# A change to a kernel

A Trainium2 kernel in Tile. Each change is traced through the code before it is run; then its result is given, and at the end why.

## The inputs

From the reference program:

~~~python
D_MODEL = 1024
BATCH = 1
SEQ = 512
DEPTH = 1
N_MEM = 256
D_MIX = D_MODEL
D_HGRN = D_MIX // 2
D_POOL = D_MIX - D_HGRN
HGRN_HEADS = 4
HGRN_HEAD_DIM = D_HGRN // HGRN_HEADS
CHUNK = 64
POOL_WINDOWS = (2, 4, 8, 16)
POOL_GROUPS = len(POOL_WINDOWS)
POOL_GROUP_DIM = D_POOL // POOL_GROUPS
D_IN_PROJ = 4 * D_HGRN + D_POOL
D_FF = ((8 * D_MODEL // 3 + 255) // 256) * 256
XA_HEADS = 4
XA_HEAD_DIM = D_MODEL // XA_HEADS
ALPHA = (2.0 * DEPTH) ** 0.25
BETA = (8.0 * DEPTH) ** -0.25
LN_EPS = 1e-5
RMS_EPS = 1e-6
kernel_name = "hymba_hgrn2_pool_macaron_deepnorm"
_drawn_inputs = setup_inputs
def setup_inputs(seed: int = 0) -> dict:
    key = jax.random.key(seed)
    ks = jax.random.split(key, 26)
    L = DEPTH
    nrm = lambda k, shape, scale: jax.random.normal(k, shape, jnp.float32) * scale
    return {
        "x": nrm(ks[0], (BATCH, SEQ, D_MODEL), 1.0),
        "mem": nrm(ks[1], (BATCH, N_MEM, D_MODEL), 1.0),
        "w_ffn1_in": nrm(ks[2], (L, D_MODEL, 2 * D_FF), D_MODEL ** -0.5),
        "w_ffn1_out": nrm(ks[3], (L, D_FF, D_MODEL), BETA * D_FF ** -0.5),
        "ln1_g": 1.0 + nrm(ks[4], (L, D_MODEL), 0.02),
        "ln1_b": nrm(ks[5], (L, D_MODEL), 0.02),
        "w_mix_in": nrm(ks[6], (L, D_MODEL, D_IN_PROJ), D_MODEL ** -0.5),
        "hgrn_lb": nrm(ks[7], (L + 1, D_HGRN), 0.5),
        "hgrn_gnorm": 1.0 + nrm(ks[8], (L, HGRN_HEAD_DIM), 0.02),
        "pool_w": nrm(ks[9], (L, POOL_GROUPS, POOL_GROUP_DIM, POOL_GROUP_DIM), POOL_GROUP_DIM ** -0.5),
        "pool_scale": 1.0 + nrm(ks[10], (L, D_POOL), 0.1),
        "w_mix_out": nrm(ks[11], (L, D_MIX, D_MODEL), BETA * D_MIX ** -0.5),
        "ln2_g": 1.0 + nrm(ks[12], (L, D_MODEL), 0.02),
        "ln2_b": nrm(ks[13], (L, D_MODEL), 0.02),
        "xa_wq": nrm(ks[14], (L, D_MODEL, D_MODEL), D_MODEL ** -0.5),
        "xa_wk": nrm(ks[15], (L, D_MODEL, D_MODEL), D_MODEL ** -0.5),
        "xa_wv": nrm(ks[16], (L, D_MODEL, D_MODEL), BETA * D_MODEL ** -0.5),
        "xa_wo": nrm(ks[17], (L, D_MODEL, D_MODEL), BETA * D_MODEL ** -0.5),
        "ln3_g": 1.0 + nrm(ks[18], (L, D_MODEL), 0.02),
        "ln3_b": nrm(ks[19], (L, D_MODEL), 0.02),
        "w_ffn2_in": nrm(ks[20], (L, D_MODEL, 2 * D_FF), D_MODEL ** -0.5),
        "w_ffn2_out": nrm(ks[21], (L, D_FF, D_MODEL), BETA * D_FF ** -0.5),
        "ln4_g": 1.0 + nrm(ks[22], (L, D_MODEL), 0.02),
        "ln4_b": nrm(ks[23], (L, D_MODEL), 0.02),
    }
def setup_inputs(seed=0):
    import zlib
    import numpy as np
    out = dict(_drawn_inputs(seed))
    spreads = {}
    factors = {'ln1_g': 2.789,
     'hgrn_lb': 5.199,
     'hgrn_gnorm': 22.901,
     'ln2_g': 2.862,
     'ln2_b': 2.712,
     'ln3_g': 2.884,
     'ln3_b': 2.806,
     'ln4_g': 7.951,
     'ln4_b': 8.21,
     'pool_scale': 3.48}
    for name, (base, spread) in spreads.items():
        noise = np.random.default_rng([zlib.crc32(name.encode()), seed]).standard_normal(out[name].shape)
        drawn = base * np.exp(spread * noise) if base else spread * noise
        out[name] = __import__('jax').numpy.asarray(drawn.astype(out[name].dtype))
    for name, factor in factors.items():
        out[name] = (out[name] * factor).astype(out[name].dtype)
    return out
~~~

## The kernel

This version passes the check below.

~~~python
from contextlib import ExitStack
import numpy as np
import concourse.bass as bass
import concourse.tile as tile
from concourse import mybir
from concourse._compat import with_exitstack
F32 = mybir.dt.float32
F32R = mybir.dt.float32r
I32 = mybir.dt.int32
AF = mybir.ActivationFunctionType
ALU = mybir.AluOpType
AX = mybir.AxisListType
P = 128
S = 512
D = 1024
KT = D // P
NT = S // P
FF = 2816
FT = FF // P
H = 4
NMEM = 256
LEVELS = [1, 2, 4, 8, 16, 32, 64]
ALPHA = 2.0 ** 0.25
LN_EPS = 1e-5
RMS_EPS = 1e-6
XA_SCALE = 1.0 / 16.0
@with_exitstack
def layer_kernel(ctx: ExitStack, tc: tile.TileContext, a, out):
    nc = tc.nc
    const = ctx.enter_context(tc.tile_pool(name="const", bufs=1))
    big = ctx.enter_context(tc.tile_pool(name="big", bufs=13))
    wp = ctx.enter_context(tc.tile_pool(name="wp", bufs=4))
    res = ctx.enter_context(tc.tile_pool(name="res", bufs=1))
    sm = ctx.enter_context(tc.tile_pool(name="sm", bufs=6))
    st = ctx.enter_context(tc.tile_pool(name="st", bufs=4))
    scr = ctx.enter_context(tc.tile_pool(name="scr", bufs=1, space=bass.MemoryType.DRAM))
    psum = ctx.enter_context(tc.tile_pool(name="psum", bufs=6, space=bass.MemoryType.PSUM))
    def b8(shape, dt, name):
        return big.tile(shape, dt, tag="b8", name=name)
    def mm_ps(name):
        return psum.tile([P, 512], F32, tag="mm", name=name)
    def tr_ps(name):
        return psum.tile([P, 512], F32, tag="tr", name=name, bufs=2)
    def mm3(o, lh, ll, rh, rl, first, last):
        nc.tensor.matmul(o, lh, rh, start=first, stop=False)
        nc.tensor.matmul(o, lh, rl, start=False, stop=False)
        nc.tensor.matmul(o, ll, rh, start=False, stop=last)
    def q4(shape, name):
        return wp.tile(shape, F32R, tag="q", name=name, bufs=7)
    def raw4(shape, name):
        return wp.tile(shape, F32, tag="raw", name=name, bufs=7)
    def split(src, hi, lo):
        nc.scalar.copy(out=hi, in_=src)
        nc.vector.tensor_tensor(out=lo, in0=src, in1=hi.bitcast(F32), op=ALU.subtract)
    last = [None]
    def wblock(src, name, stay=False):
        raw = raw4([P, 1024], f"raw_{name}")
        last[0] = nc.sync.dma_start(raw, src).ins
        if stay:
            both = b8([P, 2, 1024], F32R, f"ws_{name}")
            hi, lo = both[:, 0, :], both[:, 1, :]
        else:
            hi, lo = q4([P, 1024], f"whi_{name}"), q4([P, 1024], f"wlo_{name}")
        split(raw, hi, lo)
        return hi, lo
    def quarter(name):
        return b8([P, 4, 2, 256], F32R, name)
    def parts(T):
        return [(T[:, k, 0, :], T[:, k, 1, :]) for k in range(4)]
    xt = [b8([P, 2, 2, S], F32R, f"xT{q}") for q in range(4)]
    xf = [b8([P, 4, S], F32, f"xf{i}") for i in range(2)]
    zero = const.tile([P, P], F32, name="zero")
    nc.vector.memset(zero, 0.0)
    idle = tr_ps("idle")
    for i in range(9):
        nc.tensor.matmul(idle[:, :P], zero, zero, start=True, stop=True)
    ps0 = [mm_ps(f"first{i}") for i in range(4)]
    for k in range(KT):
        x = xf[k // 4][:, k % 4, :]
        nc.sync.dma_start(x, a["xT"][k])
        raw = raw4([P, 512], f"rawx{k}")
        nc.sync.dma_start(raw, a["first"][k])
        q = q4([P, 2, 512], f"qx{k}")
        xh, xl = xt[k // 2][:, k % 2, 0, :], xt[k // 2][:, k % 2, 1, :]
        split(x, xh, xl)
        split(raw, q[:, 0, :], q[:, 1, :])
        for i in range(4):
            wsl = slice(i * P, (i + 1) * P)
            mm3(ps0[i], q[:, 0, wsl], q[:, 1, wsl], xh, xl, k == 0, k == KT - 1)
    first = [(ps0[0], ps0[1]), (ps0[2], ps0[3])]
    lo_, hi_ = slice(0, 256), slice(256, 512)
    def quarters_of(xT):
        if len(xT) == 4:
            return {"b11": parts(xT[0]), "b21": parts(xT[2]), "b22": parts(xT[3])}
        return {n: [(x[:, sl], y[:, sl]) for x, y in xT[k0:k0 + 4]]
                for n, k0, sl in (("b11", 0, lo_), ("b21", 4, lo_), ("b22", 4, hi_))}
    def add_sums(xq, todo):
        T = {}
        for n, o, x, y, sl in todo:
            nc.vector.tensor_tensor(out=o, in0=x, in1=y, op=ALU.add)
            if n not in T:
                T[n] = quarter(f"x{n}")
                xq[n] = parts(T[n])
            split(o, T[n][:, :, 0, sl], T[n][:, :, 1, sl])
    xT = [(xt[k // 2][:, k % 2, 0, :], xt[k // 2][:, k % 2, 1, :]) for k in range(KT)]
    def sums_first():
        xs = [b8([P, 2, 4, 256], F32, f"xs{i}") for i in range(2)]
        t1, t2, t3, t4 = xs[0][:, 0], xs[0][:, 1], xs[1][:, 0], xs[1][:, 1]
        return [("t1", t1, xf[0][:, :, lo_], xf[0][:, :, hi_], lo_), ("t2", t2, t1, xf[1][:, :, hi_], lo_),
                ("t3", t3, xf[0][:, :, hi_], xf[1][:, :, hi_], lo_), ("t4", t4, t2, xf[1][:, :, lo_], lo_)]
    def sums_tiles(ys):
        todo = []
        for u in range(2):
            p, q, r, s = (ys[i][:, u, k:k + 4, :] for i in range(2) for k in (0, 4))
            sl = slice(u * P, (u + 1) * P)
            todo.append([("t1", p, p, r, sl), ("t2", p, p, s, sl), ("t3", r, r, s, sl), ("t4", p, p, q, sl)])
        return [x for pair in zip(*todo) for x in pair]
    ident = const.tile([P, P], F32, name="ident")
    nc.sync.dma_start(ident, a["ident"])
    mhalf = const.tile([P, 4], F32, name="mhalf")
    nc.vector.memset(mhalf, -0.5)
    h = [res.tile([P, D], F32, name=f"h{t}") for t in range(NT)]
    def ln_bcast(g, b):
        G, B = raw4([P, D], "G"), raw4([P, D], "B")
        nc.sync.dma_start(G, g.partition_broadcast(P))
        nc.sync.dma_start(B, b.partition_broadcast(P))
        return G, B
    def ln_tile(t, stats, GB, eps):
        G, B = GB
        mv = st.tile([P, 2], F32, tag="mv", name="mv")
        nc.vector.bn_aggr(mv, stats)
        ve = st.tile([P, 1], F32, tag="ve", name="ve")
        nc.vector.tensor_scalar(ve, mv[:, 1:2], eps, None, op0=ALU.add)
        rstd = st.tile([P, 1], F32, tag="rstd", name="rstd")
        nc.gpsimd.tensor_tensor(out=rstd, in0=ve, in1=mhalf[:, 0:1], op=ALU.pow)
        for hf in range(2):
            sl = slice(hf * 512, hf * 512 + 512)
            nc.vector.scalar_tensor_tensor(
                out=h[t][:, sl], in0=h[t][:, sl], scalar=mv[:, 0:1], in1=G[:, sl],
                op0=ALU.subtract, op1=ALU.mult)
            nc.vector.scalar_tensor_tensor(
                out=h[t][:, sl], in0=h[t][:, sl], scalar=rstd, in1=B[:, sl],
                op0=ALU.mult, op1=ALU.add)
    def transpose_h(t, tiles, ys=None):
        if ys is not None:
            if t % 2 == 0:
                ys.append(b8([P, 2, KT, P], F32, f"y{t // 2}"))
        for hf in range(2):
            ps = tr_ps(f"trh{t}{hf}")
            for j in range(4):
                k = hf * 4 + j
                nc.tensor.transpose(ps[:, j * P:(j + 1) * P], h[t][:, k * P:(k + 1) * P], ident)
            pv = ps.rearrange("p (a b n) -> p a b n", a=2, b=2)
            if ys is None:
                for q in range(2):
                    T = tiles[hf * 2 + q]
                    tsl = slice(t * P, (t + 1) * P)
                    split(pv[:, q], T[:, :, 0, tsl], T[:, :, 1, tsl])
            else:
                T = tiles[hf * 2 + t // 2]
                tsl = slice(t % 2 * P, (t % 2 + 1) * P)
                split(ps.rearrange("p (k n) -> p k n", k=4), T[:, :, 0, tsl], T[:, :, 1, tsl])
                nc.scalar.copy(out=ys[t // 2][:, t % 2, hf * 4:hf * 4 + 4, :], in_=ps.rearrange("p (k n) -> p k n", k=4))
    def out_gemm(wsrc, nkt, act, alpha, g, b, eps, name, final=False, order=None, stay=4, ys=None, pre=None):
        nb = nkt // 2
        order = list(range(nb)) if order is None else order
        tiles = None
        stats = [st.tile([P, 2, 6], F32, tag=f"stats{t}", name=f"stats{t}", bufs=1) for t in range(NT)]
        for hf in range(2):
            ps = [None] * NT
            head = nb - (2 if hf == 0 else stay)
            def part(t, i, w):
                if ps[t] is None:
                    ps[t] = mm_ps(f"{name}ps{hf}{t}")
                hi, lo = w
                for j in range(2):
                    ah, al = act(order[i] * 2 + j)
                    tsl = slice(t * P, (t + 1) * P)
                    wh, wl = hi[:, j * 512:(j + 1) * 512], lo[:, j * 512:(j + 1) * 512]
                    nc.tensor.matmul(ps[t], ah[:, tsl], wh, start=i == 0 and j == 0, stop=False)
                    nc.tensor.matmul(ps[t], ah[:, tsl], wl, start=False, stop=False)
                    nc.tensor.matmul(ps[t], al[:, tsl], wh, start=False, stop=i == nb - 1 and j == 1)
            for i in range(head):
                w = wblock(wsrc[hf, order[i]], f"{name}{hf}_{i}")
                for t in range(NT):
                    part(t, i, w)
            ws = [wblock(wsrc[hf, order[i]], f"{name}{hf}_{i}", stay=hf == 1 and i < head + 3) for i in range(head, nb)]
            if hf == 1:
                GB = ln_bcast(g, b)
                if pre is not None:
                    pre()
            for t in range(NT):
                for i, w in enumerate(ws):
                    part(t, head + i, w)
                sl = slice(hf * 512, hf * 512 + 512)
                nc.vector.scalar_tensor_tensor(
                    out=h[t][:, sl], in0=h[t][:, sl], scalar=float(alpha), in1=ps[t],
                    op0=ALU.mult, op1=ALU.add)
                nc.vector.bn_stats(stats[t][:, hf, :], h[t][:, sl])
                if hf == 1:
                    ln_tile(t, stats[t], GB, eps)
                    if final:
                        for q in range(2):
                            nc.sync.dma_start(out[t * P:(t + 1) * P, q * 512:(q + 1) * 512], h[t][:, q * 512:(q + 1) * 512])
                    else:
                        if t == 0:
                            tiles = [quarter(f"{name}T{q}") if ys is not None else b8([P, 2, 2, S], F32R, f"{name}T{q}")
                                     for q in range(4)]
                        transpose_h(t, tiles, ys)
        if final:
            return None
        if ys is not None:
            return tiles
        return [(tiles[k // 2][:, k % 2, 0, :], tiles[k // 2][:, k % 2, 1, :]) for k in range(KT)]
    class Sums:
        def __init__(self, wsrc, name):
            self.w, self.name, self.T = wsrc, name, {}
            self.copies = [(p, b) for b in range(4) for p in ("t1", "t3", "t2", "t4")]
            self.adds = list(self.copies)
        def copy(self, behind, of=("t1", "t3", "t2", "t4"), engine=None):
            todo = [c for c in self.copies if c[0] in of]
            if todo:
                p, b = todo[0]
                self.copies.remove(todo[0])
                T = self.T[p, b] = scr.tile([P, 1024], F32, name=f"{self.name}{p}{b}")
                with tc.issue_after(behind):
                    (engine or nc.sync).dma_start(T, self.w[p in ("t3", "t2"), b + 4 * (p in ("t2", "t4"))])
        def add(self, behind):
            if self.adds and self.adds[0] in self.T:
                p, b = self.adds.pop(0)
                x = {"t1": lambda: self.w[1, b], "t3": lambda: self.w[1, b + 4],
                     "t2": lambda: self.T["t1", b], "t4": lambda: self.T["t2", b]}[p]()
                with tc.issue_after(behind):
                    nc.gpsimd.dma_start(self.T[p, b], x, accum_op=ALU.add, max_dma_last_dim=8192)
        def step(self, q):
            seen = st.tile([P, 1], F32, tag="seen", name="seen")
            ins = nc.gpsimd.tensor_tensor(out=seen, in0=q[:, 0, 0:1].bitcast(F32), in1=mhalf[:, 0:1], op=ALU.mult).ins
            for _ in range(2):
                self.add(ins)
            for _ in range(2):
                self.copy(ins, engine=nc.gpsimd)
    def strassen_gemm(wsrc, gt, S_, alpha, g, b, eps, name, final, pre):
        tiles = None
        stats = [st.tile([P, 2, 6], F32, tag=f"stats{t}", name=f"stats{t}", bufs=1) for t in range(NT)]
        lo, hi = slice(0, 256), slice(256, 512)
        quarter_ = {"a11": [gt[0][:, :, lo], gt[1][:, :, lo]], "a12": [gt[2][:, :, lo], gt[3][:, :, lo]],
                    "a21": [gt[0][:, :, hi], gt[1][:, :, hi]], "a22": [gt[2][:, :, hi], gt[3][:, :, hi]]}
        def left(p):
            T = []
            for i in range(2):
                t = b8([P, 4, 2, 256], F32R, f"{name}{p}{i}")
                split(quarter_[p][i], t[:, :, 0, :], t[:, :, 1, :])
                T.append(t)
            return T
        def combine(o, x, y, op):
            for i in range(2):
                nc.vector.tensor_tensor(out=quarter_[o][i], in0=quarter_[x][i], in1=quarter_[y][i], op=op)
        def right(p):
            direct = {"b11": (0, 0), "b21": (0, 4), "b22": (1, 4)}
            for i in range(4):
                src = wsrc[direct[p][0], direct[p][1] + i] if p in direct else S_.T[p, i]
                yield wblock(src, f"{name}{p}{i}")
        def product(T, p, ps, opens, ends):
            for i, (wh, wl) in enumerate(right(p)):
                for j in range(2):
                    k = 2 * i + j
                    csl = slice(j * 512, (j + 1) * 512)
                    for t in range(2):
                        tsl = slice(t * P, (t + 1) * P)
                        ah, al = T[k // 4][:, k % 4, 0, tsl], T[k // 4][:, k % 4, 1, tsl]
                        for n, (x, y) in enumerate(((ah, wh), (ah, wl), (al, wh))):
                            nc.tensor.matmul(ps[t], x, y[:, csl], start=opens and k == 0 and n == 0,
                                             stop=ends and k == 7 and n == 2, skip_group_check=True)
        def add(t, hf, ps, scale, op=ALU.add):
            sl = slice(hf * 512, hf * 512 + 512)
            if scale:
                nc.vector.scalar_tensor_tensor(out=h[t][:, sl], in0=h[t][:, sl], scalar=float(alpha), in1=ps,
                                               op0=ALU.mult, op1=op)
            else:
                nc.vector.tensor_tensor(out=h[t][:, sl], in0=h[t][:, sl], in1=ps, op=op)
        u, v, w = ([mm_ps(f"{name}{n}{t}") for t in range(2)] for n in "uvw")
        L = left("a11")
        quarter_["s1"] = [x for x in [b8([P, 2, 4, 256], F32, f"{name}s1")] for x in (x[:, 0], x[:, 1])]
        product(L, "b11", u, True, False)
        combine("s1", "a21", "a22", ALU.subtract)
        L = left("s1")
        for t in range(2):
            add(t, 0, u[t], True)
        product(L, "t1", v, True, False)
        combine("a21", "a11", "a21", ALU.subtract)
        combine("a11", "s1", "a11", ALU.subtract)
        L = left("a11")
        for t in range(2):
            add(2 + t, 1, v[t], True)
        product(L, "t2", u, False, False)
        L = left("a12")
        for t in range(2):
            add(t, 1, u[t], True, ALU.subtract)
        product(L, "b21", w, True, False)
        combine("a12", "a12", "a11", ALU.add)
        L = left("a21")
        gs = {}
        for k in range(16, FT, 2):
            T = gs[k // 2] = b8([P, 2, 2, S], F32R, f"{name}gs{k // 2}")
            split(gt[k // 4][:, k % 4:k % 4 + 2, :], T[:, :, 0, :], T[:, :, 1, :])
        product(L, "t3", u, False, False)
        L = left("a12")
        for t in range(2):
            add(2 + t, 1, u[t], False, ALU.subtract)
        product(L, "b22", v, False, False)
        L = left("a22")
        product(L, "t4", u, False, False)
        ws = [[wblock(wsrc[hf, kb], f"{name}{hf}_{kb}", stay=hf == 0 or kb < 10) for kb in range(8, FT // 2)]
              for hf in range(2)]
        GB = ln_bcast(g, b)
        if pre is not None:
            pre()
        for t in range(NT):
            tsl = slice(t * P, (t + 1) * P)
            for hf in range(2):
                if t < 2:
                    ps = (w, v)[hf][t]
                else:
                    ps = u[t - 2] if hf == 0 else mm_ps(f"{name}x{t}")
                for i, (wh, wl) in enumerate(ws[hf]):
                    for j in range(2):
                        csl = slice(j * 512, (j + 1) * 512)
                        ah, al = gs[8 + i][:, j, 0, tsl], gs[8 + i][:, j, 1, tsl]
                        for n, (x, y) in enumerate(((ah, wh), (ah, wl), (al, wh))):
                            nc.tensor.matmul(ps, x, y[:, csl], start=t >= 2 and hf == 1 and i == 0 and j == 0 and n == 0,
                                             stop=i == 2 and j == 1 and n == 2, skip_group_check=True)
                add(t, hf, ps, t >= 2 and hf == 0)
                nc.vector.bn_stats(stats[t][:, hf, :], h[t][:, hf * 512:hf * 512 + 512])
            ln_tile(t, stats[t], GB, eps)
            if final:
                for q in range(2):
                    nc.sync.dma_start(out[t * P:(t + 1) * P, q * 512:(q + 1) * 512], h[t][:, q * 512:(q + 1) * 512])
            else:
                if t == 0:
                    tiles = [b8([P, 2, 2, S], F32R, f"{name}T{q}") for q in range(4)]
                transpose_h(t, tiles)
        if final:
            return None
        return [(tiles[k // 2][:, k % 2, 0, :], tiles[k // 2][:, k % 2, 1, :]) for k in range(KT)]
    def proj_T(w, X, n=S, name="pj"):
        hi, lo = w
        ps = mm_ps(name)
        for k in range(KT):
            wsl = slice(k * P, (k + 1) * P)
            mm3(ps[:, :n], hi[:, wsl], lo[:, wsl], X[k][0], X[k][1], k == 0, k == KT - 1)
        return ps[:, :n]
    def proj_T2(ws, X, name, halves=False):
        pss = [mm_ps(f"{name}{i}") for i in range(len(ws))]
        for th in range(2):
            tsl = slice(th * 256, (th + 1) * 256)
            for (hi, lo), ps in zip(ws, pss):
                for k in range(KT):
                    wsl = slice(k * P, (k + 1) * P)
                    xh, xl = X[k][th] if halves else (x[:, tsl] for x in X[k])
                    mm3(ps[:, tsl], hi[:, wsl], lo[:, wsl], xh, xl, k == 0, k == KT - 1)
        return pss
    RIGHT = {"a11": "b11", "a12": "b21", "s1": "t1", "s2": "t2", "s3": "t3", "s4": "b22", "a22": "t4"}
    BANK = {"a11": "u", "s2": "u", "s3": "u", "a22": "u", "s1": "v", "s4": "v", "a12": "w"}
    def ffn(win, wout, xT, todo, g, b, name, final, first=None, lead=2, pre=None, ws0=None, sums_out=None, spare=None):
        gt = [b8([P, 4, S], F32, f"{name}g{q}") for q in range(-(-FT // 4))]
        raws, s1s, pairs, quads, ps, sg, c22 = {}, {}, {}, {}, {}, {}, {}
        X = quarters_of(xT)
        def place(j, u):
            n = len(raws)
            if spare is not None and n < 33 and n % 11 in (2, 5, 8, 10):
                return h[(2, 5, 8, 10).index(n % 11)]
            if spare is None and (j - 2) % 4 == 3:
                if j not in pairs:
                    pairs[j] = b8([P, 2, 1024], F32, f"{name}raw{j}")
                return pairs[j][:, u, :]
            return raw4([P, 1024], f"raw_{name}{'gu'[u]}{j}")
        def load(j, u):
            if (j, u) not in raws:
                raws[j, u] = place(j, u)
                nc.sync.dma_start(raws[j, u], win[u * FT + j])
        def quad(j, p):
            if (j, p) not in quads:
                load(j, 0)
                if p not in ("a11", "a12"):
                    load(j, 1)
                    sums(j)
                src = {"a11": lambda: raws[j, 0][:, :512], "a12": lambda: raws[j, 0][:, 512:],
                       "a22": lambda: raws[j, 1][:, 512:], "s1": lambda: s1s[j], "s2": lambda: raws[j, 0][:, :512],
                       "s3": lambda: raws[j, 1][:, :512], "s4": lambda: raws[j, 0][:, 512:]}[p]()
                q = q4([P, 2, 512], f"q{name}{p}_{j}")
                split(src, q[:, 0, :], q[:, 1, :])
                quads[j, p] = q
            return quads[j, p]
        def sums(j):
            if j in s1s:
                return
            s1 = s1s[j] = sm.tile([P, 512], F32, tag="s1", name=f"{name}s1_{j}", bufs=2)
            a11, a12 = raws[j, 0][:, :512], raws[j, 0][:, 512:]
            a21, a22 = raws[j, 1][:, :512], raws[j, 1][:, 512:]
            nc.vector.tensor_tensor(out=s1, in0=a21, in1=a22, op=ALU.subtract)
            nc.vector.tensor_tensor(out=a21, in0=a11, in1=a21, op=ALU.subtract)
            nc.vector.tensor_tensor(out=a11, in0=s1, in1=a11, op=ALU.subtract)
            nc.vector.tensor_tensor(out=a12, in0=a12, in1=a11, op=ALU.add)
        lo, hi = slice(0, 256), slice(256, 512)
        def glu_half(j, sl, up):
            nc.vector.tensor_tensor(out=gt[j // 4][:, j % 4, sl], in0=sg[j][:, sl], in1=up, op=ALU.mult)
        def product(j, p):
            q = quad(j, p)
            bank = BANK[p]
            opens = p in ("a11", "s1", "a12")
            if opens:
                ps[j, bank] = (tr_ps if bank == "w" else mm_ps)(f"{name}{bank}")[:, :256]
            o, x = ps[j, bank], X[RIGHT[p]]
            ends = p in ("a22", "s4", "a12")
            for k in range(4):
                wsl = slice(k * P, (k + 1) * P)
                for n, (w, r) in enumerate(((0, 0), (0, 1), (1, 0))):
                    nc.tensor.matmul(o, q[:, w, wsl], x[k][r], start=opens and k == 0 and n == 0,
                                     stop=ends and k == 3 and n == 2, skip_group_check=True)
            u, v = ps.get((j, "u")), ps.get((j, "v"))
            if p == "a12":
                sg[j] = sm.tile([P, S], F32, tag="sg", name=f"{name}sg")
                nc.scalar.copy(out=sg[j][:, lo], in_=ps[j, "w"])
            elif p == "a11":
                nc.vector.tensor_tensor(out=sg[j][:, lo], in0=sg[j][:, lo], in1=u, op=ALU.add)
            elif p == "s1":
                c22[j] = sm.tile([P, 256], F32, tag="c22", name=f"{name}c22", bufs=4)
                nc.scalar.copy(out=c22[j], in_=v)
            elif p == "s4":
                nc.scalar.copy(out=sg[j][:, hi], in_=v)
            elif p == "s2":
                nc.vector.tensor_tensor(out=sg[j][:, hi], in0=sg[j][:, hi], in1=u, op=ALU.subtract)
                nc.scalar.activation(sg[j], sg[j], AF.Silu)
            elif p == "s3":
                nc.vector.tensor_tensor(out=c22[j], in0=c22[j], in1=u, op=ALU.subtract)
                glu_half(j, hi, c22[j])
            elif p == "a22":
                glu_half(j, lo, u)
        if first is None:
            first = []
            for j in range(2):
                ws = ws0 if j == 0 else [wblock(win[j + u * FT], f"{name}{'gu'[u]}{j}") for u in range(2)]
                first.append(proj_T2(ws, [[parts(xT[2 * (k // 4) + th])[k % 4] for th in range(2)] for k in range(KT)],
                                     f"{name}p", True))
        for j, (pg, pu) in enumerate(first):
            sg[j] = sm.tile([P, S], F32, tag="sg", name=f"{name}sg")
            nc.scalar.activation(sg[j], pg, AF.Silu)
            glu_half(j, slice(0, S), pu)
        order = list(range(len(first), FT))
        begun, ended = [], []
        def begin(most):
            if len(begun) < len(order) and len(begun) - len(ended) < most:
                j = order[len(begun)]
                begun.append(j)
                product(j, "a12")
                product(j, "a11")
        for j in order[:lead]:
            begin(lead)
        add_sums(X, todo())
        for gi in range(0, len(order), 2):
            two = order[gi:gi + 2]
            for j in two:
                product(j, "s1")
            for j in order[max(gi - 2, 0):gi]:
                product(j, "a22")
                ended.append(j)
            for p in ("s4", "s2"):
                for j in two:
                    product(j, p)
            begin(4)
            for j in two:
                product(j, "s3")
            begin(4)
            if len(begun) >= 4:
                sums_out.step(quads[begun[-1], "a11"])
        if not final:
            for t in range(NT):
                nc.sync.dma_start(h[t], a["x"][t * P:(t + 1) * P, :])
        for j in order[-2:]:
            product(j, "a22")
        return strassen_gemm(wout, gt, sums_out, 2.0 * ALPHA, g, b, 4.0 * LN_EPS, name, final, pre)
    FQ, FF_, FG, FV = 0, 4, 8, 12
    wf = []
    X1 = ffn(a["w1in"], a["w1out"], xT, sums_first, a["ln1_g"], a["ln1_b"], "f1", False, first=first, spare=h, sums_out=Sums(a["w1out"], "f1"),
             pre=lambda: wf.extend(wblock(a["wmix"][FF_ + hd], f"wf{hd}") for hd in range(2)))
    masks = const.tile([P, len(LEVELS), 64], F32, name="masks")
    nc.sync.dma_start(masks, a["masks"])
    masks = masks.bitcast(I32)
    identu = ident.bitcast(I32)
    recip = const.tile([P, 16], F32, name="recip")
    nc.sync.dma_start(recip, a["recip"].partition_broadcast(P))
    hlb = const.tile([P, 2, H], F32, name="hlb")
    nc.sync.dma_start(hlb, a["hgrn_lb"])
    gn = const.tile([P, 1], F32, name="gn")
    nc.sync.dma_start(gn, a["gnorm"])
    psc = const.tile([P, 4], F32, name="psc")
    nc.sync.dma_start(psc, a["pool_scale"])
    pw = const.tile([P, 4, P], F32, name="pw")
    lmx = const.tile([P, H], F32, name="lmx")
    nc.vector.tensor_tensor(out=lmx, in0=hlb[:, 0, :], in1=hlb[:, 1, :], op=ALU.max)
    le = const.tile([P, 2, H], F32, name="le")
    for r in range(2):
        nc.vector.tensor_tensor(out=le[:, r, :], in0=hlb[:, r, :], in1=lmx, op=ALU.subtract)
    nc.scalar.activation(le, le, AF.Exp)
    lsum = const.tile([P, H], F32, name="lsum")
    nc.vector.tensor_tensor(out=lsum, in0=le[:, 0, :], in1=le[:, 1, :], op=ALU.add)
    nc.vector.reciprocal(lsum, lsum)
    lb = const.tile([P, H], F32, name="lb")
    nc.vector.tensor_tensor(out=lb, in0=le[:, 0, :], in1=lsum, op=ALU.mult)
    oml = const.tile([P, H], F32, name="oml")
    nc.vector.tensor_scalar(oml, lb, -1.0, 1.0, op0=ALU.mult, op1=ALU.add)
    nc.sync.dma_start(pw, a["pool_w"])
    QP = b8([P, H, S], F32, "QP")
    KR = b8([P, H, S], F32, "KR")
    T0 = b8([P, H * S], F32, "T0")
    pf01 = proj_T2(wf, X1, "pf")
    for hd in range(H):
        pf = pf01[hd] if hd < 2 else proj_T(wblock(a["wmix"][FF_ + hd], f"wf{hd}"), X1, name="pf")
        sl = slice(hd * S, (hd + 1) * S)
        nc.scalar.activation(T0[:, sl], pf, AF.Sigmoid)
        nc.vector.tensor_scalar(T0[:, sl], T0[:, sl], oml[:, hd:hd + 1], lb[:, hd:hd + 1],
                                op0=ALU.mult, op1=ALU.add)
        nc.vector.tensor_scalar(KR[:, hd, :], T0[:, sl], -1.0, 1.0, op0=ALU.mult, op1=ALU.add)
    for hd in range(H):
        pq = proj_T(wblock(a["wmix"][FQ + hd], f"wq{hd}"), X1, name="pq")
        nc.scalar.activation(QP[:, hd, :], pq, AF.Silu)
    scT = b8([P, H * NT, P], F32, "scT")
    nc.gpsimd.memset(scT, 0.0)
    for hd in range(H):
        ps = tr_ps("dg")
        for c in range(NT):
            cs = slice(c * P, (c + 1) * P)
            nc.tensor.matmul(ps[:, cs], KR[:, hd, cs], QP[:, hd, cs], start=True, stop=True)
        nc.vector.copy_predicated(
            scT[:, hd * NT:(hd + 1) * NT, :],
            identu.unsqueeze(1).to_broadcast([P, NT, P]),
            ps.rearrange("p (c t) -> p c t", c=NT))
        nc.vector.tensor_tensor(out=QP[:, hd, :], in0=QP[:, hd, :], in1=T0[:, hd * S:(hd + 1) * S], op=ALU.mult)
    V = b8([P, NT, S], F32, "V")
    vps = [mm_ps(f"vps{t}") for t in range(NT)]
    for blk in range(4):
        hi, lo = wblock(a["wmixi"][blk], f"wi{blk}")
        for t in range(NT):
            tsl = slice(t * P, (t + 1) * P)
            for j in range(2):
                k = blk * 2 + j
                wsl = slice(j * 512, (j + 1) * 512)
                nc.tensor.matmul(vps[t], X1[k][0][:, tsl], hi[:, wsl], start=k == 0, stop=False)
                nc.tensor.matmul(vps[t], X1[k][0][:, tsl], lo[:, wsl], start=False, stop=False)
                nc.tensor.matmul(vps[t], X1[k][1][:, tsl], hi[:, wsl], start=False, stop=k == KT - 1)
    for t in range(NT):
        nc.scalar.copy(out=V[:, t, :], in_=vps[t])
    mg = {q: b8([P, 2, 2, S], F32R, f"mg{q}") for q in (2, 3)}
    def mslot(k):
        return mg[k // 2][:, k % 2, 0, :], mg[k // 2][:, k % 2, 1, :]
    pooled = {}
    def pool_in(g):
        w = 2 << g
        pv = proj_T(wblock(a["wmix"][FV + g], f"wv{g}"), X1, name="pv")
        A = [sm.tile([P, 16 + S], F32, tag="s1" if i else "sg", name=f"pl{g}{i}", bufs=2 if i else None) for i in range(3)]
        for t in A:
            nc.gpsimd.memset(t[:, :16], 0.0)
        nc.scalar.copy(out=A[0][:, 16:], in_=pv)
        cur = 0
        for i in range(g + 1):
            d = 1 << i
            nx = 1 if cur != 1 else 2
            nc.gpsimd.tensor_tensor(out=A[nx][:, 16:], in0=A[cur][:, 16:], in1=A[cur][:, 16 - d:16 + S - d], op=ALU.add)
            cur = nx
        ed = st.tile([P, 16], F32, tag="ed", name="ed")
        nc.vector.tensor_tensor(out=ed[:, :w], in0=A[cur][:, 16:16 + w], in1=recip[:, :w], op=ALU.mult)
        pl = A[0][:, 16:]
        nc.vector.tensor_tensor(out=pl[:, :w], in0=ed[:, :w], in1=pl[:, :w], op=ALU.subtract)
        nc.vector.scalar_tensor_tensor(out=pl[:, w:], in0=A[cur][:, 16 + w:], scalar=1.0 / w, in1=pl[:, w:],
                                       op0=ALU.mult, op1=ALU.subtract)
        pooled[g] = pl
    def pool_out(g):
        pm = mm_ps("pm")
        nc.tensor.matmul(pm, pw[:, g, :], pooled[g], start=True, stop=True)
        mh, ml = mslot(4 + g)
        nc.scalar.activation(mh, pm, AF.Copy, scale=psc[:, g:g + 1])
        nc.vector.scalar_tensor_tensor(out=ml, in0=pm, scalar=psc[:, g:g + 1], in1=mh.bitcast(F32),
                                       op0=ALU.mult, op1=ALU.subtract)
    GS = b8([P, H, S], F32, "GS")
    def gate(hd):
        pg = proj_T(wblock(a["wmix"][FG + hd], f"wg{hd}"), X1, name="pgt")
        nc.scalar.activation(GS[:, hd, :], pg, AF.Silu)
    Tc = T0
    n_t = H * S
    QPf = QP.rearrange("p h s -> p (h s)")
    KRf = KR.rearrange("p h s -> p (h s)")
    Tlev = [raw4([P, 1024], f"Tlev{i}") for i in range(2)]
    toff = 0
    sums2 = Sums(a["w2out"], "f2")
    for li, m in enumerate(LEVELS):
        nblk = 64 // m
        n2 = n_t // 2
        Tn = Tlev[0] if li == 0 else Tlev[1][:, toff:toff + n2]
        toff += 0 if li == 0 else n2
        tv = Tc[:, :n_t].rearrange("p (n two) -> p n two", two=2)
        nc.gpsimd.tensor_tensor(out=Tn, in0=tv[:, :, 0], in1=tv[:, :, 1], op=ALU.mult)
        for g in range(2):
            ps = tr_ps(f"lv{m}")
            for i in range(8):
                hd, c = 2 * g + i // NT, i % NT
                cs = slice(c * P, (c + 1) * P)
                rhs = QP[:, hd, cs].rearrange("p (n two m) -> p n two m", two=2, m=m)[:, :, 1, :]
                nc.tensor.matmul(ps[:, i * 64:(i + 1) * 64].rearrange("p (n m) -> p n m", m=m),
                                 KR[:, hd, cs], rhs, start=True, stop=True)
            dst = scT[:, g * 8:(g + 1) * 8, :].rearrange("p c (n two m) -> p c n two m", two=2, m=m)
            for i in range(8):
                nc.vector.copy_predicated(
                    dst[:, i, :, 1, :],
                    masks[:, li, :].rearrange("p (n m) -> p n m", m=m),
                    ps[:, i * 64:(i + 1) * 64].rearrange("p (n m) -> p n m", m=m))
            half = H * S // 2
            gsl = slice(g * half, (g + 1) * half)
            nb = half // (2 * m)
            qv = QPf[:, gsl].rearrange("p (n two m) -> p n two m", two=2, m=m)[:, :, 1, :]
            kv = KRf[:, gsl].rearrange("p (n two m) -> p n two m", two=2, m=m)[:, :, 0, :]
            tg = tv[:, g * nb:(g + 1) * nb, :]
            nc.vector.tensor_tensor(out=qv, in0=qv, in1=tg[:, :, 0:1].to_broadcast([P, nb, m]), op=ALU.mult)
            nc.vector.tensor_tensor(out=kv, in0=kv, in1=tg[:, :, 1:2].to_broadcast([P, nb, m]), op=ALU.mult)
        if li < 4:
            pool_in(3 - li)
        else:
            gate(li - 4)
        sums2.copy(last[0], ("t2", "t4"))
        if 0 < li < 5:
            pool_out(4 - li)
        Tc, n_t = Tn, n2
    Tch = Tc.rearrange("p (h c) -> p h c", h=H)
    gate(3)
    sums2.copy(last[0], ("t2", "t4"))
    mT = []
    mtiles = [b8([P, 4, 2, NMEM], F32R, f"mT{q}") for q in range(2)]
    for k in range(KT):
        raw = sm.tile([P, NMEM], F32, tag="sg", name=f"mraw{k}")
        nc.sync.dma_start(raw, a["memT"][:, k, :])
        hi, lo = mtiles[k // 4][:, k % 4, 0, :], mtiles[k // 4][:, k % 4, 1, :]
        split(raw, hi, lo)
        mT.append((hi, lo))
    KM = [b8([P, 4, 2, NMEM], F32R, f"KM{q}") for q in range(2)]
    def mem_key(k):
        pk = proj_T(wblock(a["wk"][k], f"wk{k}"), mT, NMEM, name="pk")
        split(pk, KM[k // 4][:, k % 4, 0, :], KM[k // 4][:, k % 4, 1, :])
    states = [None]
    Sall = b8([P, NT - 1, S], F32, "Sall")
    for c in range(NT - 1):
        cs = slice(c * P, (c + 1) * P)
        ps = tr_ps("krt")
        for hd in range(H):
            nc.tensor.transpose(ps[:, hd * P:(hd + 1) * P], KR[:, hd, cs], ident)
        krT = sm.tile([P, S], F32, tag="sg", name="krT")
        nc.scalar.copy(out=krT, in_=ps)
        ps2 = tr_ps("sup")
        for hd in range(H):
            hs = slice(hd * P, (hd + 1) * P)
            nc.tensor.matmul(ps2[:, hs], krT[:, hs], V[:, c, hs], start=True, stop=True)
        Sn = Sall[:, c, :]
        if c == 0:
            nc.vector.tensor_copy(Sn, ps2)
        else:
            for hd in range(H):
                hs = slice(hd * P, (hd + 1) * P)
                nc.vector.scalar_tensor_tensor(
                    out=Sn[:, hs], in0=states[c][:, hs], scalar=Tch[:, hd, c:c + 1], in1=ps2[:, hs],
                    op0=ALU.mult, op1=ALU.add)
        states.append(Sn)
    for q in range(2):
        mg[q] = b8([P, 2, 2, S], F32R, f"mg{q}")
    os_ = []
    for c in range(NT):
        cs = slice(c * P, (c + 1) * P)
        ps = mm_ps("o")
        for hd in range(H):
            hs = slice(hd * P, (hd + 1) * P)
            nc.tensor.matmul(ps[:, hs], scT[:, hd * NT + c, :], V[:, c, hs], start=True, stop=c == 0)
            if c > 0:
                nc.tensor.matmul(ps[:, hs], QP[:, hd, cs], states[c][:, hs], start=False, stop=True)
        ss = st.tile([P, H], F32, tag="ss", name="ss")
        o = sm.tile([P, S], F32, tag="sg", name="o")
        for hd in range(H):
            hs = slice(hd * P, (hd + 1) * P)
            nc.scalar.activation(o[:, hs], ps[:, hs], AF.Square, accum_out=ss[:, hd:hd + 1])
        nc.vector.tensor_scalar(ss, ss, 1.0 / P, RMS_EPS, op0=ALU.mult, op1=ALU.add)
        rs = st.tile([P, H], F32, tag="rs", name="rs")
        nc.gpsimd.tensor_tensor(out=rs, in0=ss, in1=mhalf, op=ALU.pow)
        nc.vector.tensor_tensor(out=o.rearrange("p (h d) -> p h d", h=H),
                                in0=ps.rearrange("p (h d) -> p h d", h=H),
                                in1=rs.unsqueeze(2).to_broadcast([P, H, P]), op=ALU.mult)
        os_.append(o)
    for k in range(3):
        mem_key(k)
    for c, o in enumerate(os_):
        cs = slice(c * P, (c + 1) * P)
        pt = tr_ps("ot")
        for hd in range(H):
            hs = slice(hd * P, (hd + 1) * P)
            nc.tensor.transpose(pt[:, hs], o[:, hs], ident)
        og = sm.tile([P, S], F32, tag="sg", name="og")
        nc.vector.scalar_tensor_tensor(
            out=og.rearrange("p (h d) -> p h d", h=H), in0=pt.rearrange("p (h d) -> p h d", h=H),
            scalar=gn[:, 0:1], in1=GS[:, :, cs], op0=ALU.mult, op1=ALU.mult)
        ov = og.rearrange("p (a b n) -> p a b n", a=2, b=2)
        for q in range(2):
            split(ov[:, q], mg[q][:, :, 0, cs], mg[q][:, :, 1, cs])
    X2 = out_gemm(a["wmixo"], KT, mslot, ALPHA, a["ln2_g"], a["ln2_b"], LN_EPS, "mo", order=[2, 3, 0, 1])
    for k in range(3, KT):
        mem_key(k)
    VM = [b8([P, 2, D], F32R, f"VM{q}") for q in range(2)]
    for hf in range(2):
        ps = [mm_ps(f"vm{hf}{t}") for t in range(2)]
        for blk in range(4):
            hi, lo = wblock(a["wv"][hf, blk], f"wv{hf}{blk}")
            for t in range(2):
                tsl = slice(t * P, (t + 1) * P)
                for j in range(2):
                    k = blk * 2 + j
                    wsl = slice(j * 512, (j + 1) * 512)
                    nc.tensor.matmul(ps[t], mT[k][0][:, tsl], hi[:, wsl], start=k == 0, stop=False)
                    nc.tensor.matmul(ps[t], mT[k][0][:, tsl], lo[:, wsl], start=False, stop=False)
                    nc.tensor.matmul(ps[t], mT[k][1][:, tsl], hi[:, wsl], start=False, stop=k == KT - 1)
        for t in range(2):
            sl = slice(hf * 512, (hf + 1) * 512)
            split(ps[t], VM[t][:, 0, sl], VM[t][:, 1, sl])
    Q, PP, OT = {}, {}, {}
    def xq(hd):
        Q[hd] = b8([P, 2, 2, S], F32R, f"q{hd}")
        ws = [wblock(a["wq"][2 * hd + j], f"wxq{hd}{j}") for j in range(2)]
        pqs = proj_T2(ws, X2, "pxq") if hd == 0 else [proj_T(w, X2, name="pxq") for w in ws]
        for j in range(2):
            split(pqs[j], Q[hd][:, j, 0, :], Q[hd][:, j, 1, :])
    def scores(hd):
        q = Q[hd]
        PP[hd] = []
        for tp in range(2):
            ps = mm_ps("sc")
            for ti in range(2):
                tsl = slice((tp * 2 + ti) * P, (tp * 2 + ti + 1) * P)
                for j in range(2):
                    k = 2 * hd + j
                    kh, kl = KM[k // 4][:, k % 4, 0, :], KM[k // 4][:, k % 4, 1, :]
                    mm3(ps[:, ti * NMEM:(ti + 1) * NMEM], q[:, j, 0, tsl], q[:, j, 1, tsl], kh, kl, j == 0, j == 1)
            sv = ps.rearrange("p (t m) -> p t m", t=2)
            mx = st.tile([P, 2], F32, tag="mx", name="mx")
            nc.vector.reduce_max(out=mx, in_=sv, axis=AX.X)
            nc.vector.tensor_scalar(mx, mx, -XA_SCALE, None, op0=ALU.mult)
            e = sm.tile([P, S], F32, tag="sg", name="e")
            sume = st.tile([P, 2], F32, tag="sume", name="sume")
            for ti in range(2):
                msl = slice(ti * NMEM, (ti + 1) * NMEM)
                nc.scalar.activation(e[:, msl], ps[:, msl], AF.Exp, bias=mx[:, ti:ti + 1], scale=XA_SCALE,
                                     accum_out=sume[:, ti:ti + 1])
            nc.vector.reciprocal(sume, sume)
            for ti in range(2):
                msl = slice(ti * NMEM, (ti + 1) * NMEM)
                nc.vector.tensor_scalar(e[:, msl], e[:, msl], sume[:, ti:ti + 1], None, op0=ALU.mult)
            PP[hd].append(e)
    def attend(hd):
        PT = b8([P, 2, 2, S], F32R, f"PT{hd}")
        for m in range(2):
            pt = tr_ps("pt")
            for t in range(NT):
                nc.tensor.transpose(pt[:, t * P:(t + 1) * P],
                                    PP[hd][t // 2][:, (t % 2) * NMEM + m * P:(t % 2) * NMEM + (m + 1) * P], ident)
            split(pt, PT[:, m, 0, :], PT[:, m, 1, :])
        return PT
    def values(hd, PT):
        oT = b8([P, 2, 2, S], F32R, f"oT{hd}")
        for j in range(2):
            po = mm_ps("po")
            csl = slice((2 * hd + j) * P, (2 * hd + j + 1) * P)
            for m in range(2):
                mm3(po, VM[m][:, 0, csl], VM[m][:, 1, csl], PT[:, m, 0, :], PT[:, m, 1, :], m == 0, m == 1)
            split(po, oT[:, j, 0, :], oT[:, j, 1, :])
        OT[hd] = oT
    xq(0)
    xq(1)
    scores(0)
    xq(2)
    p0 = attend(0)
    scores(1)
    values(0, p0)
    xq(3)
    p1 = attend(1)
    scores(2)
    values(1, p1)
    p2 = attend(2)
    scores(3)
    values(2, p2)
    values(3, attend(3))
    ys, wx = [], []
    X3 = out_gemm(a["wo"], KT, lambda k: (OT[k // 2][:, k % 2, 0, :], OT[k // 2][:, k % 2, 1, :]),
                  ALPHA, a["ln3_g"], a["ln3_b"], LN_EPS, "xo", ys=ys,
                  pre=lambda: wx.extend(wblock(a["w2in"][u * FT], f"f2{'gu'[u]}0") for u in range(2)))
    ffn(a["w2in"], a["w2out"], X3, lambda: sums_tiles(ys), a["ln4_g"], a["ln4_b"], "f2", True, ws0=wx,
        sums_out=sums2)
def _cols(w):
    k, n = w.shape
    return np.ascontiguousarray(w.reshape(k // P, P, n // P, P).transpose(2, 1, 0, 3)).reshape(n // P, P, k)
def _rows(w):
    k, n = w.shape
    return np.ascontiguousarray(
        w.reshape(k // 256, 2, P, n // 512, 512).transpose(3, 0, 2, 1, 4)).reshape(n // 512, k // 256, P, 1024)
def _masks():
    m_ = np.zeros((P, len(LEVELS), 64), np.float32)
    for li, m in enumerate(LEVELS):
        for j in range(64):
            n = j // m
            m_[n * 2 * m:n * 2 * m + m, li, j] = 1
    return m_
def _layout(x, mem, w_ffn1_in, w_ffn1_out, ln1_g, ln1_b, w_mix_in, hgrn_lb, hgrn_gnorm, pool_w, pool_scale,
            w_mix_out, ln2_g, ln2_b, xa_wq, xa_wk, xa_wv, xa_wo, ln3_g, ln3_b, w_ffn2_in, w_ffn2_out, ln4_g, ln4_b):
    x = np.asarray(x)[0]
    mem = np.asarray(mem)[0]
    f = lambda v: np.asarray(v)[0]
    mix = f(w_mix_in)
    d = {
        "x": x,
        "xT": x.T.reshape(KT, P, S),
        "first": np.concatenate([f(w_ffn1_in)[:, c:c + P].reshape(KT, P, P) for c in (0, FF, P, FF + P)], axis=2),
        "memT": mem.T.reshape(KT, P, NMEM).transpose(1, 0, 2),
        "w1in": _cols(f(w_ffn1_in)),
        "w1out": _rows(f(w_ffn1_out)),
        "w2in": _cols(f(w_ffn2_in)),
        "w2out": _rows(f(w_ffn2_out)),
        "wmix": _cols(np.concatenate([mix[:, :1024], mix[:, 1536:]], axis=1)),
        "wmixi": _rows(mix[:, 1024:1536])[0],
        "wmixo": _rows(f(w_mix_out)),
        "wq": _cols(f(xa_wq)),
        "wk": _cols(f(xa_wk)),
        "wv": _rows(f(xa_wv)),
        "wo": _rows(f(xa_wo)),
        "hgrn_lb": np.asarray(hgrn_lb).reshape(2, H, P).transpose(2, 0, 1),
        "gnorm": f(hgrn_gnorm).reshape(P, 1),
        "pool_w": f(pool_w).transpose(1, 0, 2),
        "pool_scale": f(pool_scale).reshape(4, P).T,
        "ident": np.eye(P, dtype=np.float32),
        "masks": _masks(),
        "recip": (1.0 / np.arange(1, 17)).astype(np.float32),
    }
    for i, (g, b) in enumerate(((ln1_g, ln1_b), (ln2_g, ln2_b), (ln3_g, ln3_b), (ln4_g, ln4_b)), 1):
        d[f"ln{i}_g"], d[f"ln{i}_b"] = f(g), f(b)
    return {k: np.ascontiguousarray(v) for k, v in d.items()}
def kernel(**inputs):
    import concourse.bacc as bacc
    from concourse.bass_utils import run_bass_kernel_spmd
    nc = bacc.Bacc("TRN2", target_bir_lowering=False, num_devices=1)
    arrays, aps = {}, {}
    for name, v in _layout(**inputs).items():
        arrays[f"in_{name}"] = v
        aps[name] = nc.dram_tensor(f"in_{name}", v.shape, mybir.dt.from_np(v.dtype), kind="ExternalInput").ap()
    out = nc.dram_tensor("out_0", (S, D), F32, kind="ExternalOutput").ap()
    with tile.TileContext(nc) as tc:
        layer_kernel(tc, aps, out)
    r = run_bass_kernel_spmd(nc, [arrays], core_ids=[0])
    return np.asarray(r.results[0]["out_0"]).reshape(1, S, D)
~~~

## The check

Each version is built for the chip and then run in the instruction-level simulator with its race detector on. The run must end, and the outputs must be finite and agree with the reference within bounds. A version can fail by a data race, a semaphore race, a deadlock, NaN or inf, wrong values, a read of memory that it has not written, or a refusal by the build. The simulator fills memory that was never written with NaN and refuses most reads of bytes that still belong to an earlier tile. Tile gives a tile its slot at its first write; tiles of one tag take their slots in the order in which the code first writes them, while other ready work may be reordered; a deadlock over slots is found when the kernel is built. The race detector takes semaphore waits and drains, with what follows from them, as order. Queue order serves between TensorE's matmuls and transposes, except in the row-tile case below; on another engine it does not order a compute instruction's write after an earlier compute instruction's read, whatever the distance. It also counts as data races, when nothing orders them, two engines on one PSUM bank and 32-partition quadrant, reads included; two matmuls from different row tiles of one tiling mode into one bank and quadrant; and two Pool instructions in which different Q7 cores both read or both write the same 16 partitions, the cores being counted from each operand's start partition. A wait on an engine's compute instruction covers its earlier compute instructions. Most reads of SBUF or PSUM bytes last written under another tensor's name are refused, padding included.

## Change 1, to the kernel above

~~~diff
--- before.py
+++ after.py
@@ -713,6 +713,11 @@
         ps = [mm_ps(f"vm{hf}{t}") for t in range(2)]
         for blk in range(4):
             hi, lo = wblock(a["wv"][hf, blk], f"wv{hf}{blk}")
+            if hf == 0 and blk == 0:
+                dd = scr.tile([P, 1024], F32R, name="dd")
+                nc.sync.dma_start(dd, hi)
+                hi = q4([P, 1024], "hi2")
+                nc.sync.dma_start(hi, dd)
             for t in range(2):
                 tsl = slice(t * P, (t + 1) * P)
                 for j in range(2):
~~~

### Trace

1. The diff has one hunk, in the VM loop, taken only at `hf == 0 and blk == 0`. It adds `dd`, a DRAM tile [128, 1024] of F32R in pool `scr` (bufs=1). It adds `nc.sync.dma_start(dd, hi)`, an SBUF read and DRAM write. It adds a tile `hi2` through `q4`, tag `q` (bufs=7), [128, 1024] of F32R. It adds `nc.sync.dma_start(hi, dd)` into that tile. The name `hi` is rebound for the matmuls of this block. No PSUM bank, loop bound or matmul index changes.

2. Who writes the bytes of `hi` before the first new read? `wblock(a["wv"][0, 0], "wv00")` has stay=False, so hi and lo are two `q4` tiles, and `split(raw, hi, lo)` runs `nc.scalar.copy(out=hi, in_=src)` over all 1024 columns. The first DMA therefore reads written bytes. The subtract that makes lo reads the old hi and is traced before the rebinding, so lo belongs to the same rounding. Tile puts the semaphore wait between the ScalarE write and the DMA. This read closes.

3. Is `dd` fully written before it is read, and in order? The first DMA writes 128 x 1024 elements and the second reads the same region. The Trainium skill's page on DMA says two DMAs on one queue are not ordered by that queue, and that the completion semaphore is what orders them. Both accesses are to a tile-pool tile, so Tile records the read after write and emits that wait. There is no race here.

4. Does `dd` collide with a tile of `scr`? The 16 Sums tiles of each layer are allocated as `scr.tile([P, 1024], F32, name=f"{self.name}{p}{b}")` in a pool with bufs=1, and t1 tiles remain live while t2 tiles are made from them. They have separate names. The name `dd` matches none of them, and DRAM has room for 512 KiB. This closes.

5. Can the seven `q` slots deadlock? First writes run whi00, wlo00, hi2, then whi01, wlo01, and so on. At block 0 three slots are held. The old hi is released after the first DMA and the subtract; hi2 and lo are released after the matmuls of k=0 and 1. At block 1 five are held at most, at block 2 seven, and at block 3 the slots of block 0 come free through matmuls that need only `X`-independent `mT`, hi2 and lo. At hf=1, blk=3 the pattern is the old one, two per block. No cycle appears. Each `q` slot already holds 4 KiB per partition, and [128, 1024] F32R is 4 KiB, so space does not grow.

6. Do the matmul operands stay right? hi2 has the shape and dtype of the old tile, and `hi[:, wsl]` with wsl 0:512 and 512:1024 covers it. The moving operand remains F32R in SBUF, and the four matmul groups that read it (t=0,1 and j=0,1) see the copied bytes if the copy is legal.

7. Is each new DMA legal for its engine? Both are issued from `nc.sync`, which is HWDGE. For both, the destination dtype is F32R: `dd` in the first and hi2 in the second. The Trainium skill's DMA page states that a cast during DMA is SWDGE only, that the split is enforced at build time, and that a float32r source is read as float32, so a float32r destination always casts. The equal dtypes of `dd` and `hi` do not help: the source counts as float32 and the destination as float32r, which are different dtypes.

8. Does the kernel otherwise DMA into F32R? `wblock` lands in `raw4`, which is F32; `xf`, `rawx`, `mraw`, `ident`, `masks`, G, B and the spare `h` are F32. The only F32R writers are ScalarE and VectorE through `split`, and the activation and subtract in `pool_out`. The `gpsimd.dma_start` lines move F32 to F32. So no existing line performs a sync DMA with an F32R destination, and neither new line bitcasts to F32.

9. Weighing: ordering, slots, coverage and values all close. The first new line asks a sync-queue DMA to cast float32 to float32r. The engine rule forbids that on every schedule, and the rule is enforced while the kernel is built, before any simulation. The forecast is a refusal by the build at `nc.sync.dma_start(dd, hi)`.

Verdict before the run: the build refuses it (chance of passing: 6 in 100).

### Result

The version was refused by the build.

~~~text
ValueError: only gpsimd can initiate dmas that cast (dtypes that differ, or float32r to float32r), but attempted to cast in_=AP(tensor=Tile(name='whi_wv00_5783', shape=VecI64([128, 1024]), dtype=dt.float32r, base_partition=0, manual_sbuf_range=None, manual_base_name=None, donated_from=None), offset=0, ap=[[1024, 128], [1, 1024]], const_val=None, runtime_checks=(), dep_tracking_offset=None) to out=AP(tensor=Tile(name='dd_5787', shape=VecI64([128, 1024]), dtype=dt.float32r, base_partition=0, manual_sbuf_range=None, manual_base_name=None, donated_from=None), offset=0, ap=[[1024, 128], [1, 1024]], const_val=None, runtime_checks=(), dep_tracking_offset=None)
  line 861, in kernel: layer_kernel(tc, aps, out)
  line 718, in layer_kernel: nc.sync.dma_start(dd, hi)
~~~

## Trying a fix

Step 7 found this fault. The message names `in_` as `whi_wv00_5783` and `out` as `dd_5787`, both [128, 1024] float32r, at line 718; only gpsimd may start that pair. The unprinted-in-message `nc.sync.dma_start(hi, dd)` has the same pair, so both move to `nc.gpsimd`.

~~~diff
--- before.py
+++ after.py
@@ -716,7 +716,7 @@
             if hf == 0 and blk == 0:
                 dd = scr.tile([P, 1024], F32R, name="dd")
-                nc.sync.dma_start(dd, hi)
+                nc.gpsimd.dma_start(dd, hi)
                 hi = q4([P, 1024], "hi2")
-                nc.sync.dma_start(hi, dd)
+                nc.gpsimd.dma_start(hi, dd)
             for t in range(2):
                 tsl = slice(t * P, (t + 1) * P)
~~~

Both copies now start on the engine that may cast, and `hi2` keeps a float32r write for its matmuls. Rounding values that `split` already rounded should change nothing. No tile is added, so the seven `q` slots and the `scr` space stay as traced. The remaining risks are a further rule for float32r in DRAM, and the second DMA waiting on the Pool queue for a `q` slot. Both look small. Chance of passing: 88 in 100.

The patched version passed the check.

The run confirms that the build accepts both DMAs from `nc.gpsimd` and that order, slots and values then hold; the patched version was not run on a chip. The patch cures the fault and keeps the round trip through `dd` and `hi2`, giving up only the issue from `nc.sync`. The first copy might have stayed there with an F32 `dd` and `hi.bitcast(F32)`, which no run tested. Neither moved line was tested alone.

## Why change 1 failed

The deciding rule is in the message and in the Trainium skill's DMA page: a float32r destination always casts, and a cast during DMA belongs to SWDGE, issued from GpSimd. The builder stops at the first such call while it traces the kernel, before any scheduling. Before the change, `wblock` loaded into `raw4`, which is F32, and `split` made the F32R tiles on ScalarE and VectorE, so no DMA had an F32R destination.

On a chip. The build refuses this version, so no program exists and nothing reaches a chip.

The trace in hindsight. The forecast was right. Step 7 decided it, by applying the DMA page's float32r rule to two operands of equal dtype, and step 8 holds too. The recount of `q` slots in step 5, three, five and seven against bufs=7, holds. The refusal settled only the legality of the first DMA and left steps 3 to 6 not run. The patched version passed with the same tiles and the same copies, issued from `nc.gpsimd`, which agrees with those steps on order, slots and values.

To carry over. When a change adds a DMA on sync or scalar that touches an F32R tile, check the destination dtype: a float32r destination always counts as a cast, from a float32r source too, and only gpsimd may issue it, however equal the two dtypes look.
